# A change to a kernel

A Trainium2 kernel in raw Bass. Each change is traced through the code before it is run; then its result is given, and at the end why.

## The inputs

From the reference program:

~~~python
D_MODEL = 1024
BATCH = 1
SEQ = 256
DEPTH = 2
EPS = 1e-6
MIX_WIDTH = 512
N_BRANCH = 4
RET_HEADS = 4
RET_DK = MIX_WIDTH // RET_HEADS
RET_DV = MIX_WIDTH // RET_HEADS
RET_CHUNK = 128
ROPE_BASE = 10000.0
CONV_CH = MIX_WIDTH
CONV_WIDTH = 31
GMLP_CH = MIX_WIDTH
GMLP_GROUPS = 4
GMLP_GROUP_CH = GMLP_CH // GMLP_GROUPS
GMLP_CHUNK = 128
SWA_HEADS = 8
SWA_KV_HEADS = 2
SWA_GROUP = SWA_HEADS // SWA_KV_HEADS
SWA_HEAD_DIM = MIX_WIDTH // SWA_HEADS
SWA_WINDOW = 128
SWA_BLOCK = 128
REL_BUCKETS = 32
REL_MAX_DIST = 128
D_FF = ((8 * D_MODEL + 3 * 256 - 1) // (3 * 256)) * 256
RET_COLS = 4 * MIX_WIDTH
CONV_COLS = 2 * CONV_CH
GMLP_COLS = 2 * GMLP_CH
SWA_COLS = (SWA_HEADS + 2 * SWA_KV_HEADS) * SWA_HEAD_DIM
GATE_COLS = N_BRANCH * D_MODEL
IN_COLS = RET_COLS + CONV_COLS + GMLP_COLS + SWA_COLS + GATE_COLS
IN_SPLITS = [RET_COLS, RET_COLS + CONV_COLS, RET_COLS + CONV_COLS + GMLP_COLS,
             RET_COLS + CONV_COLS + GMLP_COLS + SWA_COLS]
N_MEM = 256
def setup_inputs(seed=0):
    out = dict(first_inputs(seed))
    for name, value in second_inputs(seed + 1).items():
        if name != "x":
            out[name + "_2"] = value
    return out
def setup_inputs(seed=0):
    import zlib
    import numpy as np
    out = dict(_drawn_inputs(seed))
    spreads = {}
    factors = {'swa_sinks': 5.183,
     'mem_2': 8.0,
     'attn_norm_2': 8.0,
     'ffn_norm_2': 8.0,
     'mem_norm_2': 8.0,
     'w_mem_kv_2': 8.0,
     'conv_b_2': 8.0,
     'a_w_in_2': 3.767,
     'a_gate_b_2': 8.0,
     'a_cmp_pos_2': 8.0,
     'a_cmp_w1_2': 7.925,
     'a_cmp_b1_2': 26.688,
     'a_cmp_w2_2': 6.07,
     'a_cmp_b2_2': 64.0,
     'b_w_in_2': 6.371,
     'kv_norm_2': 27.069,
     'w_kv_shared_2': 3.378,
     'b_fgate_2': 200.0,
     'final_norm_2': 26.299}
    for name, (base, spread) in spreads.items():
        noise = np.random.default_rng([zlib.crc32(name.encode()), seed]).standard_normal(out[name].shape)
        drawn = base * np.exp(spread * noise) if base else spread * noise
        out[name] = __import__('jax').numpy.asarray(drawn.astype(out[name].dtype))
    for name, factor in factors.items():
        out[name] = (out[name] * factor).astype(out[name].dtype)
    return out
~~~

## The kernel

This version passes the check below. Parts that the changes do not touch are left out, as marked.

~~~python
import math
from contextlib import ExitStack
import numpy as np
# ... lines 4 to 9 stand in the diff
P = 128
D_MODEL = 1024
SEQ = 256
NT = SEQ // P
KT = D_MODEL // P
DEPTH = 2
# ... lines 16 to 21 left out
D_FF = 2816
FF_PANELS = D_FF // 256
FF_KT = D_FF // P
# ... lines 25 to 34 left out
SLOTS = 4
AHEAD = 1
SKEW = 512
PRM_LOADS = 16
# ... lines 39 to 44 stand in the diff
              + ["AA", "AA"]
              + ["AD", "AD"]
# ... lines 47 to 56 left out
U_FF = 47
U_DOWN = 69
L_UNITS = 80
def taken(engine, panel):
    return sum(engine in e for e in PANEL_EVAC[:panel + 1])
# ... lines 62 to 65 left out
U2_UP, U2_DOWN = (20, 69), (42, 91)
N2_ATT, N2_FFN, N2_MEM, N2_KV, N2_B1, N2_POS, N2_END = 0, 16, 32, 48, 56, 60, 92
NORM_ATT, NORM_MEM, NORM_FFN, NORM_FINAL = (0, 3), 1, (2, 4), 5
def taken2(engine, panel):
    return sum(engine in e for e in PANEL2_EVAC[:panel + 1])
# ... lines 71 to 108 left out
class Signal:
    def __init__(self, sem, per, ahead=0):
        self.sem, self.per, self.ahead = sem, per, ahead
    def __call__(self, layer, k):
        return self.sem, layer * self.per + (k + self.ahead)
class Chain:
    def __init__(self, engine, sem):
        self.engine, self.sem, self.n = engine, sem, 0
    def link(self, ins):
        self.mark(ins)
        self.engine.wait_ge(self.sem, self.n)
# ... lines 120 to 127 left out
def build(nc, t, out):
    ctx = ExitStack()
# ... lines 130 to 135 stand in the diff
            return Signal(sem(name), per, ahead)
        scratch = nc.dram_tensor("bias_rows", (8, P * SKEW + TRI), F32, kind="Internal").ap()
        const = {}
        for name, shape in [("ident", [P, P]), ("rope_c", [P, NT, P]), ("rope_s", [P, NT, P]),
                            ("decay", [P, 4, TRI]), ("upper", [P, P])]:
            const[name] = sb(name, shape)
# ... lines 142 to 160 stand in the diff
        kTt = zr[:, 1, 0:2, :]
        yr = zr[:, :, 0, :]
# ... lines 163 to 168 left out
        S = sb("S", [P, 8, TRI])
# ... lines 170 to 173 left out
        prm = sb("prm", [P, R_END])
# ... lines 175 to 201 left out
        for name, shape in [("causal", [P, TRI]), ("rope2_c", [P, NT, HD]), ("rope2_s", [P, NT, HD]),
                            ("cmp_ok", [P, NT, N_CMP]), ("cmp_neg", [P, NT, N_CMP]),
                            ("ropec_c", [N_CMP, HD]), ("ropec_s", [N_CMP, HD])]:
# ... lines 205 to 209 left out
        def piece(flat, start, size, pattern=None, **sizes):
            part = flat[:, start:start + size]
            return part.rearrange(pattern, **sizes) if pattern else part
# ... lines 213 to 219 left out
        tmp_flat = tmp[:, :, :].rearrange("p t d -> p (t d)")
        prm2_raw = tmp[0:N2_END, 0, 0:P]
        cv_raw = tmp[0:44, 1, :].rearrange("p (a c) -> p a c", c=P)
        prm2 = sb("prm2", [P, N2_END])
# ... lines 224 to 255 left out
        xf = piece(gates_flat, 4528, 24, "p (t h) -> p t h", t=NT)
        ef = piece(gates_flat, 4552, 24, "p (t h) -> p t h", t=NT)
        nlf = piece(gates_flat, 4576, 24, "p (t h) -> p t h", t=NT)
        dcum = piece(gates_flat, 4600, 24, "p (t h) -> p t h", t=NT)
# ... lines 260 to 266 stand in the diff
        x_in = sem("x_in")
        rel_in = sem("rel_in")
# ... lines 269 to 272 left out
        w_full = [sig(f"w_full{i}", FILL * L_UNITS // SLOTS) for i in range(SLOTS)]
        unit_done = sig("unit_done", L_UNITS)
# ... lines 275 to 281 stand in the diff
        rsc_psum, rsc_ready, ry_psum, ry_stat = sig("rsc_psum", 4), sig("rsc_ready", 4), sig("ry_psum", 1), sig("ry_stat", 1)
        ry_rstd, rya_ready, rya_psum, ysT_ret = sig("ry_rstd", 1), sig("rya_ready", 1), sig("rya_psum", 1), sig("ysT_ret", 1)
        cu_ready, cu_psum, cuT_ready = sig("cu_ready", 1), sig("cu_psum", 1), sig("cuT_ready", 1)
        cv_ready, cv_psum, cv_stat, cv_rstd = sig("cv_ready", 1), sig("cv_psum", 1), sig("cv_stat", 1), sig("cv_rstd", 1)
# ... lines 286 to 288 left out
        sw_sumsq, sw_rstd, sw_norm, sw_psum = sig("sw_sumsq", 1), sig("sw_rstd", 1), sig("sw_norm", 1), sig("sw_psum", 1)
        sw_qT, sw_kT = sig("sw_qT", 1), sig("sw_kT", 1)
        sw_sc, sw_nm, sw_exp, sw_tr, sw_pT = sig("sw_sc", 8), sig("sw_nm", 8), sig("sw_exp", 8), sig("sw_tr", 8), sig("sw_pT", 8)
        sw_o, sw_sink, sw_esink, sy_ready, sy_psum, ysT_swa = (sig("sw_o", 8), sig("sw_sink", 1), sig("sw_esink", 1),
# ... lines 293 to 299 stand in the diff
        z2_a, z2_d = sem("z2_a"), sem("z2_d")
        kvd_ready = sem("kvd_ready")
# ... lines 302 to 310 left out
        cf_za, cf_zd, cf_tr, cf_tap, cf_cv, cf_silu, cf_uT = (sem(n) for n in ("cf_za", "cf_zd", "cf_tr", "cf_tap", "cf_cv", "cf_silu", "cf_uT"))
# ... lines 312 to 320 left out
        w_out2 = t["w_out"].rearrange("l k c -> (l k) c")
        w_ffi2 = t["w_ffn_in"].rearrange("l k c -> (l k) c")
# ... lines 323 to 328 stand in the diff
        def _(sp):
            sp.dma_start(x[:, :, :], t["x"][0].rearrange("(t p) d -> p t d", p=P)).then_inc(x_in, 16)
            for name, tile in const.items():
                sp.dma_start(tile[tuple(slice(None) for _ in tile.shape)], t[name]).then_inc(const_in, 16)
            sp.dma_start(rel[:, :], t["rel_bias"]).then_inc(rel_in, 16)
            def load(layer, n, pieces):
                sp.wait_ge(*unit_done(layer, n + 1))
                for dst, src in pieces:
                    sp.dma_start(dst, src).then_inc(w_full[n % SLOTS].sem, 16)
# ... lines 338 to 346 left out
            with sp.Fori(0, DEPTH) as l:
# ... lines 348 to 384 left out
                def ff_panel(j, n, count):
                    for k0 in (0, 4):
                        m = n + k0 // 4
                        sp.wait_ge(unit_done.sem, count + k0 // 4 + 1)
                        for dst, src in gate_up(m, w_ffi2, l * D_MODEL, k0 * P, j, D_FF):
                            sp.dma_start(dst, src).then_inc(w_full[m % SLOTS].sem, 16)
# ... lines 391 to 409 left out
            for name, r0, pattern in (("attn_norm_2", N2_ATT, "l (r p) -> (l r) p"), ("ffn_norm_2", N2_FFN, "l (r p) -> (l r) p"),
# ... lines 411 to 413 left out
                sp.dma_start(prm2_raw[r0:r0 + src.shape[0], :], src).then_inc(prm2_in, 16)
# ... lines 415 to 421 left out
            def load_ffn(f):
# ... lines 423 to 427 left out
                with sp.Fori(0, (FF_PANELS - 3) // 2) as i:
                    for b in (2, 3):
                        for a in range(2):
                            m = U2_UP[f] + 2 * b + a
                            sp.wait_ge(unit_done.sem, DEPTH * L_UNITS + m + 1 + i * 4)
                            for dst, src in gate_up(m, w_up2, 0, 4 * P * a, i * 2 + b, D_FF):
                                sp.dma_start(dst, src).then_inc(w_full[m % SLOTS].sem, 16)
# ... lines 435 to 456 left out
            sp.wait_ge(*h_ready(DEPTH, NORM_FINAL + 1))
# ... lines 458 to 460 left out
        def _(g):
# ... lines 462 to 471 left out
            def rsqrt(src, dst, n, scale, done):
                g.sem_inc(hold_g, 1)
                ch.link(nc.gpsimd.tensor_scalar(var[:, 0:n], src, scale, EPS, ALU.mult, ALU.add))
                nc.gpsimd.tensor_tensor(dst, var[:, 0:n], half[:, 0:n], ALU.pow).then_inc(done, 1)
# ... lines 476 to 481 stand in the diff
                g.wait_ge(*ry_stat(l, 1))
                rsqrt(mv[:, :, 1], rs8[:, 0:8], 8, 1.0, ry_rstd.sem)
# ... lines 484 to 487 left out
                for s in range(NT):
                    ch.link(nc.gpsimd.tensor_tensor(tmp[:, s, 0:MIX], tmp[:, s, 0:MIX], lng[:, :], ALU.mult))
                    ins = nc.gpsimd.tensor_tensor(tmp[:, s, 0:MIX], tmp[:, s, 0:MIX], lnb[:, :], ALU.add)
                ins.then_inc(gv_ready.sem, 1)
                g.wait_ge(*sw_sumsq(l, 1))
# ... lines 493 to 502 stand in the diff
            tr = nc.tensor.transpose
            pe.wait_ge(const_in, 16 * len(const))
            pe.sem_inc(unit_done.sem, SLOTS)
            pe.sem_inc(ff_tr.sem, AHEAD)
            pe.wait_ge(rel_in, 16)
            mm(T[3][0:8, 0:TRI], rel[:, :], const["bucket"][:, :], start=True, stop=True).then_inc(brow_psum, 1)
# ... lines 509 to 516 left out
            def rows16(src, done):
                for c in range(8):
                    for s in range(NT):
                        ins = turn(T[c // 2], (c % 2) * SEQ + s * P, src, s, c * P)
                    if c % 2:
                        ins.then_inc(done, 1)
            def multiply(banks, act, k0, weights, first, last):
                for s in range(NT):
                    for kk, w in enumerate(weights):
# ... lines 526 to 531 stand in the diff
                def arrived(n):
                    pe.wait_ge(*w_full[n % SLOTS](l, FILL * (n // SLOTS + 1)))
# ... lines 534 to 538 left out
                def half_panel(q, a, act=of_hT):
                    n = end_of(q) - 2 + a
                    banks = banks_of(q)
# ... lines 542 to 555 left out
                rows16(h, hT_psum.sem)
                pe.wait_ge(*hT_a(l, 1))
                pe.wait_ge(*hT_d(l, 1))
# ... lines 559 to 565 left out
                for i in range(4):
                    q_h, k_h = qkT[:, i // 2, (i % 2) * SEQ:(i % 2 + 1) * SEQ], kTt[:, i // 2, (i % 2) * SEQ:(i % 2 + 1) * SEQ]
                    mm(T[i][:, 0:SEQ], k_h[:, 0:P], q_h, start=True, stop=True)
                    mm(T[i][:, SEQ:TRI], k_h[:, P:SEQ], q_h[:, P:SEQ], start=True, stop=True).then_inc(rsc_psum.sem, 1)
# ... lines 570 to 582 left out
                rows8(mix, T[2:4]).then_inc(cu_psum.sem, 1)
# ... lines 584 to 595 left out
                banks = banks_of(q)
# ... lines 597 to 601 left out
                def scores(i):
# ... lines 603 to 607 left out
                    mm(T[0][:, P:TRI], q_h[:, P:SEQ], k_h, start=True, stop=True).then_inc(sw_sc.sem, 1)
# ... lines 609 to 615 left out
                def values(i):
# ... lines 617 to 622 left out
                    mm(T[3][:, cols], p[:, SEQ:TRI], v[1], start=False, stop=True).then_inc(sw_o.sem, 1)
                for u in range(16):
# ... lines 625 to 644 left out
                    if u == 12:
                        pe.wait_ge(*sy_ready(l, 1))
                        rows8(mix, T[0:2]).then_inc(sy_psum.sem, 1)
# ... lines 648 to 653 left out
                for i, b in enumerate(BRANCH_ORDER):
# ... lines 655 to 662 left out
                    for hf in range(2):
                        q = P_BRANCH + 2 * i + hf
                        n = end_of(q) - 1
                        banks = banks_of(q)
# ... lines 667 to 671 left out
                rows16(mix, mixT_psum.sem)
                pe.wait_ge(*mixT_a(l, 1))
                pe.wait_ge(*mixT_d(l, 1))
                panel(P_OUT)
# ... lines 676 to 692 stand in the diff
                        pe.wait_ge(ff_uT.sem, free)
                    for c in range(2):
# ... lines 695 to 707 stand in the diff
                for u in range(FF_KT // 2):
                    n = U_DOWN + u
                    if u == 0:
# ... lines 711 to 725 stand in the diff
                return ring[:, n % SLOTS, 0:k * cols].rearrange("p (k c) -> p k c", k=k)
            def panel2(q, src, cols=512):
# ... lines 728 to 731 left out
                for a in range(2):
# ... lines 733 to 735 left out
                    multiply(G[2 * (q % 2):2 * (q % 2) + 2], lambda k, s: src[:, k, s * P:(s + 1) * P], 4 * a,
                             [w[:, k, :] for k in range(4)], a == 0, a == 1)
            def normed(k):
# ... lines 739 to 745 stand in the diff
            def turn_pair(bank, half_, src, s, c0):
                return tr(bank[:, half_ * SEQ + s * P:half_ * SEQ + (s + 1) * P], src[:, s, c0:c0 + P], ident[:, :])
# ... lines 748 to 753 left out
            def attention(f, row_terms=None):
                jobs = [j for j, job in enumerate(JOBS) if job[0] == f]
                def scores(j):
                    _, kind, i = JOBS[j]
                    bank = T[j % 2]
# ... lines 759 to 771 left out
                    if fgt:
                        n0, n1 = (nlf[:, s, i:i + 1].to_broadcast([P, P]) for s in range(NT))
# ... lines 774 to 786 left out
                def values(j):
# ... lines 788 to 808 left out
                    mm(G[2 + i // 6][:, cols], p[:, SEQ:TRI], v_h[1], start=False, stop=True).then_inc(at_o, 1)
# ... lines 810 to 816 left out
            def out_and_ffn(f):
# ... lines 818 to 821 left out
                panel2(Q_OUT[f], hT)
                panel2(Q_OUT[f] + 1, hT)
# ... lines 824 to 840 stand in the diff
                    if not first:
                        pe.wait_ge(cf_cv, AHEAD + done + j - 1)
                    for b in range(2):
                        for c in range(2):
# ... lines 845 to 876 stand in the diff
                panel2(q, hT)
            normed(NORM_MEM)
            panel2(2, hT)
# ... lines 880 to 891 left out
            for kv in range(2):
# ... lines 893 to 895 left out
                for ht in range(2):
                    for m in range(16):
# ... lines 898 to 900 left out
                        if ht == 1 and m % 8 == 7:
                            ins.then_inc(unit_done.sem, 1)
# ... lines 903 to 992 left out
            mm(T[3][:, N_MIX:2 * N_MIX], upones[:, P:SEQ], nlf[:, 0, :], start=False, stop=True).then_inc(fg_cum, 1)
# ... lines 994 to 998 left out
        def _(act):
# ... lines 1000 to 1006 stand in the diff
                def norm_sums(k):
# ... lines 1008 to 1011 left out
                def norm_T(k, row):
                    for c in range(4):
                        act.wait_ge(*hT_psum(l, 4 * k + c // 2 + 1))
                        ins = copy(hT[:, c, :], T[c // 2][:, (c % 2) * SEQ:(c % 2 + 1) * SEQ],
                                   scale=prm[:, row + c:row + c + 1])
                    ins.then_inc(hT_a.sem, 1)
# ... lines 1018 to 1046 left out
                for c in range(4):
                    ins = copy(ysT[:, 0, c, :], T[c // 2][:, (c % 2) * SEQ:(c % 2 + 1) * SEQ],
                               scale=prm[:, R_GN + c:R_GN + c + 1])
# ... lines 1050 to 1056 left out
                for u in range(16):
# ... lines 1058 to 1061 left out
                    if u == 0:
                        act.wait_ge(*sw_psum(l, 1))
                        copy(swk[:, :, :], T[2][:, :].rearrange("p (c s) -> p c s", c=2),
                             scale=prm[:, R_KG:R_KG + 1]).then_inc(sw_kT.sem, 1)
# ... lines 1066 to 1086 left out
                for c in range(4):
                    ins = copy(ysT[:, 1, c, :], T[c // 2][:, (c % 2) * SEQ:(c % 2 + 1) * SEQ], ACT.Silu,
                               scale=prm[:, R_CG + c:R_CG + c + 1], bias=prm[:, R_CLB + c:R_CLB + c + 1])
                ins.then_inc(ysT_conv.sem, 1)
                for b in range(2):
# ... lines 1092 to 1099 stand in the diff
                        act.wait_ge(ff_u.sem, free)
                    for s in range(NT):
                        ins = copy(sg[:, parity, s, :], G[2 * parity + s][:, 0:256], ACT.Silu)
# ... lines 1103 to 1119 stand in the diff
                else:
                    act.wait_ge(mem_in, 16)
                    act.wait_ge(*h_ready(DEPTH, k))
                    act.wait_ge(*hT_psum(DEPTH, 4 * k))
# ... lines 1124 to 1126 left out
            def norm_T2(k, outs):
                for c in range(4):
                    act.wait_ge(*hT_psum(DEPTH, 4 * k + c // 2 + 1))
                    for dst, row in outs:
                        ins = copy(dst[:, c, :], T[c // 2][:, (c % 2) * SEQ:(c % 2 + 1) * SEQ],
                                   scale=prm2[:, row + c:row + c + 1])
                ins.then_inc(hT_a.sem, 1)
            def take2(q, dst):
                act.wait_ge(*unit_done(DEPTH, SLOTS + U2_PANEL[q] + 2))
                copy(dst, G[2 * (q % 2)][:, 0:dst.shape[-1]]).then_inc(z2_a, 1)
            def pairs(bank):
                return bank[:, :].rearrange("p (c s) -> p c s", s=SEQ)
            def attention_a(f):
                for j, (layer, kind, i) in enumerate(JOBS):
# ... lines 1141 to 1146 left out
                    if kind == "mem":
                        bank = T[j % 2]
# ... lines 1149 to 1156 left out
            def out_and_ffn_a(f):
                for b in range(2):
# ... lines 1159 to 1166 stand in the diff
                    act.wait_ge(unit_done.sem, units + 2 + j * 2)
                    if not first:
                        act.wait_ge(cf_tr, 2 * done + j * 2 - 2)
                    copy(zcv[:, parity, 0, :], G[2 * parity][:, :]).then_inc(cf_za, 1)
                def tap(j, parity, first=False):
                    if not first:
                        act.wait_ge(cf_uT, done + j - 1)
                    for b in range(2):
                        act.wait_ge(cf_tr, 2 * done + j * 2 + 1 + b)
                        for c in range(2):
                            tile = 22 * b + j * 2 + c
                            ins = copy(accv[:, parity, 2 * b + c, :], T[2 * parity + b][:, c * SEQ:(c + 1) * SEQ], ACT.Identity,
                                       scale=cvp[:, f, 2, bass.ds(tile, 1)], bias=cvp[:, f, 3, bass.ds(tile, 1)])
                        ins.then_inc(cf_tap, 1)
# ... lines 1181 to 1202 stand in the diff
            norm_sums2(NORM_MEM, mem, None)
            for q in range(2):
# ... lines 1205 to 1215 left out
            act.wait_ge(*unit_done(DEPTH, SLOTS + U2_CMP + 4))
# ... lines 1217 to 1225 left out
            copy(qT2[:, 2:4, :], pairs(T[1]), scale=HD ** -0.5).then_inc(turn_a, 1)
            act.wait_ge(turn_psum, 3)
            copy(qmT[:, :, :], pairs(T[1]), scale=HD ** -0.5).then_inc(turn_a, 1)
# ... lines 1229 to 1259 left out
        def _(dve):
            v = nc.vector
            ch = Chain(dve, d_chain)
# ... lines 1263 to 1272 stand in the diff
                def take(q, dst):
                    multiplied(end_of(q))
                    v.tensor_copy(dst, G[2 * (q % 2) + 1][:, 0:dst.shape[-1]]).then_inc(z_d.sem, 1)
# ... lines 1276 to 1280 left out
                def norm_T(k, row):
                    for c in range(4, 8):
                        dve.wait_ge(*hT_psum(l, 4 * k + c // 2 + 1))
                        ins = v.tensor_scalar(hT[:, c, :], T[c // 2][:, (c % 2) * SEQ:(c % 2 + 1) * SEQ],
                                              prm[:, row + c:row + c + 1], None, ALU.mult)
                    ins.then_inc(hT_d.sem, 1)
# ... lines 1287 to 1393 left out
                for u in range(16):
# ... lines 1395 to 1401 left out
                    if 1 <= u <= 8:
# ... lines 1403 to 1406 left out
                        dve.sem_inc(hold_d, 1)
                        for a, cols in enumerate((slice(0, P), slice(P, TRI))):
                            ins = v.tensor_tensor_reduce(out=S[:, i, cols], in0=T[0][:, cols], in1=bias[:, i, cols],
                                                         scale=1.0, scalar=sinks[:, i:i + 1], op0=ALU.add, op1=ALU.max,
# ... lines 1411 to 1413 left out
                    if u == 10:
                        ch.link(v.tensor_tensor(es[:, 0:8, :], nm[:, 0:8, :],
                                                sinks[:, :].unsqueeze(2).to_broadcast([P, 8, 2]), ALU.add))
                        dve.sem_inc(sw_sink.sem, 1)
                    if u < 11:
                        taps(3 * u, 3 * u + 3)
                    if u == 11:
# ... lines 1421 to 1431 left out
                        dve.sem_inc(cv_ready.sem, 1)
# ... lines 1433 to 1466 left out
                for hf in range(2):
# ... lines 1468 to 1470 left out
                    for s in range(NT):
                        ins = v.tensor_tensor(x[:, s, cols], x[:, s, cols], G[2 * (q % 2) + s][:, :], ALU.add)
                    ins.then_inc(z_d.sem, 1)
# ... lines 1474 to 1480 stand in the diff
                        dve.wait_ge(ff_tr.sem, free)
                    for s in range(NT):
# ... lines 1483 to 1493 stand in the diff
                        cols = slice(hf * 512, (hf + 1) * 512)
                        ins = v.tensor_tensor(x[:, s, cols], x[:, s, cols], G[2 * s + hf][:, :], ALU.add)
                ins.then_inc(x_new.sem, 1)
                ch.restart()
            def norm_rows2(k, src=x):
                dve.wait_ge(*rstd_ready(DEPTH, k + 1))
# ... lines 1500 to 1502 left out
            def norm_T2(k, outs):
                for c in range(4, 8):
                    dve.wait_ge(*hT_psum(DEPTH, 4 * k + c // 2 + 1))
                    for dst, row in outs:
                        ins = v.tensor_scalar(dst[:, c, :], T[c // 2][:, (c % 2) * SEQ:(c % 2 + 1) * SEQ],
                                              prm2[:, row + c:row + c + 1], None, ALU.mult)
                ins.then_inc(hT_d.sem, 1)
            def take2(q, dst):
                dve.wait_ge(*unit_done(DEPTH, SLOTS + U2_PANEL[q] + 2))
                v.tensor_copy(dst, G[2 * (q % 2) + 1][:, 0:dst.shape[-1]]).then_inc(z2_d, 1)
# ... lines 1513 to 1534 left out
            def attention_d(f):
                jobs = [j for j, job in enumerate(JOBS) if job[0] == f]
                def maxima(j):
                    _, kind, i = JOBS[j]
                    bank, p = T[j % 2], S4[:, j % 4, :]
# ... lines 1540 to 1549 left out
                    else:
                        for s, cols in enumerate((slice(0, P), slice(P, TRI))):
                            ins = v.tensor_tensor_reduce(out=p[:, cols], in0=bank[:, cols], in1=c2["causal"][:, cols],
                                                         scale=1.0, scalar=-3e38, op0=ALU.add, op1=ALU.max,
# ... lines 1554 to 1587 left out
            def out_and_ffn_d(f):
# ... lines 1589 to 1592 left out
                for hf in range(2):
                    q = Q_OUT[f] + hf
                    dve.wait_ge(*unit_done(DEPTH, SLOTS + U2_PANEL[q] + 2))
                    cols = slice(hf * 512, (hf + 1) * 512)
                    for s in range(NT):
                        ins = v.tensor_tensor(x[:, s, cols], x[:, s, cols], G[2 * (q % 2) + s][:, :], ALU.add)
                    ins.then_inc(z2_d, 1)
# ... lines 1600 to 1606 stand in the diff
                    dve.wait_ge(unit_done.sem, units + 2 + j * 2)
                    if not first:
                        dve.wait_ge(cf_tr, 2 * done + j * 2 - 2)
                    v.tensor_copy(zcv[:, parity, 1, :], G[2 * parity + 1][:, :]).then_inc(cf_zd, 1)
                def conv(j, parity):
                    ch.restart()
                    mark = [0] * 4
                    for k in (1, 0):
                        for a in range(4):
                            b, c = a // 2, a % 2
                            if k == 1 and c == 0:
                                dve.wait_ge(cf_tap, 2 * done + j * 2 + 1 + b)
# ... lines 1619 to 1623 left out
                            ins = v.scalar_tensor_tensor(acc, T[2 * parity + b][:, c * SEQ:(c + 1) * SEQ - d],
                                                         cvp[:, f, k, bass.ds(tile, 1)], acc, ALU.mult, ALU.add)
                            mark[a] = ch.mark(ins)
                    dve.wait_ge(ch.sem, ch.n)
# ... lines 1628 to 1635 stand in the diff
                take_up(2, 0)
                conv(1, 1)
# ... lines 1638 to 1650 left out
                dve.wait_ge(*unit_done(DEPTH, SLOTS + U2_DOWN[f] + FF_KT // 2))
# ... lines 1652 to 1694 left out
            for kv in range(2):
                for g2 in range(2):
                    base = u2[:, 2 * kv + g2, :]
# ... lines 1698 to 1798 left out
~~~

## The check

Each version is built for the chip and then run in the instruction-level simulator with its race detector on. The run must end, and the outputs must be finite and agree with the reference within bounds. A version can fail by a data race, a semaphore race, a deadlock, NaN or inf, wrong values, a read of memory that it has not written, or a refusal by the build. The simulator fills memory that was never written with NaN and refuses most reads of bytes that still belong to an earlier tile.

## Change 1, to the kernel above

~~~diff
--- before.py
+++ after.py
@@ -4,6 +4,7 @@
 import concourse.bass as bass
 from concourse import mybir
 F32 = mybir.dt.float32
+F32R = mybir.dt.float32r
 ALU = mybir.AluOpType
 ACT = mybir.ActivationFunctionType
 AX = mybir.AxisListType
@@ -39,6 +40,9 @@
 SLOT_W = 2048
 LOADS = 2
 FILL = 16 * LOADS
+HALF_W = SLOT_W // 2
+HI_SLOTS = 4
+FFN_UNITS = 3 * FF_PANELS
 R_N1, R_GN, R_CB, R_CG, R_CLB, R_BS, R_N2, R_QG, R_KG, R_END = 0, 8, 12, 16, 20, 24, 28, 36, 37, 38
 PANEL_EVAC = (["AD", "AD", "AD", "AA"]
               + ["AD", "AA"]
@@ -130,6 +134,9 @@
     with ctx:
         def sb(name, shape):
             return ctx.enter_context(nc.sbuf_tensor(name, shape, F32))
+        def under(name, shape):
+            with nc.sbuf_tensor(name, shape, F32R) as tensor:
+                return tensor
         def sem(name):
             return ctx.enter_context(nc.semaphore(name))
         def sig(name, per, ahead=0):
@@ -142,19 +149,24 @@
         ident, decay, upper = const["ident"], const["decay"], const["upper"]
         x = sb("x", [P, NT, D_MODEL])
         h = sb("h", [P, NT, D_MODEL])
+        hT_lo = under("hT_lo", [P, KT, SEQ])
         hT = sb("hT", [P, KT, SEQ])
+        w_lo = under("w_lo", [P, SLOTS, SLOT_W])
         ring = sb("ring", [P, SLOTS, SLOT_W])
         tmp = sb("tmp", [P, NT, D_MODEL])
+        w_hi = under("w_hi", [P, HI_SLOTS, HALF_W])
         zr = sb("zr", [P, NT, 4, MIX])
         zc = sb("zc", [P, NT, 2, MIX])
+        hT_hi = under("hT_hi", [P, KT, SEQ])
         zg = sb("zg", [P, NT, 2, MIX])
         zs = sb("zs", [P, NT, 768])
+        uT_hi = under("uT_hi", [P, FF_KT, SEQ])
         gates = sb("gates", [P, NT, 4, D_MODEL])
         gates_flat = gates[:, :, :, :].rearrange("p t n d -> p (t n d)")
-        uT = gates_flat[:, 0:FF_KT * SEQ].rearrange("p (f s) -> p f s", s=SEQ)
         const["bucket"] = gates_flat[0:32, 6656:6656 + TRI]
         const["window"] = gates_flat[0:8, 7040:7040 + TRI]
         vrow = gates_flat[0:8, 7808:7808 + TRI]
+        uT_lo = under("uT_lo", [P, FF_KT, SEQ])
         ysT = sb("ysT", [P, 4, 4, SEQ])
         mix = sb("mix", [P, NT, D_MODEL])
         qkT = zr[:, 0, 0:2, :]
@@ -260,7 +272,7 @@
         upones = piece(gates_flat, 4624, SEQ)
         rsums = piece(gates_flat, 4896, 48, "p (a h t) -> p a h t", a=2, t=NT)
         zcv = piece(zc_flat, 0, 2048, "p (a t c) -> p a t c", a=2, t=NT)
-        accv = piece(mix[:, :, :].rearrange("p t d -> p (t d)"), 0, 2048, "p (a c s) -> p a c s", a=2, c=4)
+        accv = piece(tmp_flat, 0, 2048, "p (a c s) -> p a c s", a=2, c=4)
         G = [ctx.enter_context(nc.psum_tensor(f"G{i}", [P, 512], F32)) for i in range(4)]
         T = [ctx.enter_context(nc.psum_tensor(f"T{i}", [P, 512], F32)) for i in range(4)]
         const_in = sem("const_in")
@@ -275,7 +287,8 @@
         prm_in = sig("prm_in", 16 * PRM_LOADS)
         prm_psum, prm_ready = sig("prm_psum", 1), sig("prm_ready", 1)
         x_new, sumsq, rstd_ready, h_ready = sig("x_new", 2), sig("sumsq", 2), sig("rstd_ready", 2), sig("h_ready", 2)
-        hT_psum, hT_a, hT_d = sig("hT_psum", 8), sig("hT_a", 2), sig("hT_d", 2)
+        hT_psum, hT_a, hT_d = sig("hT_psum", 8), sig("hT_a", 1), sig("hT_d", 2)
+        hT_hi_ready = sig("hT_hi_ready", KT)
         z_a = sig("z_a", taken("A", 99))
         z_d = sig("z_d", taken("D", 99))
         rot_ready, rqk_psum, qT_ready, kT_ready = sig("rot_ready", 1), sig("rqk_psum", 4), sig("qT_ready", 1), sig("kT_ready", 1)
@@ -293,7 +306,9 @@
                                                                sig("sy_ready", 1), sig("sy_psum", 1), sig("ysT_swa", 1))
         mixT_psum, mixT_a, mixT_d = sig("mixT_psum", 4), sig("mixT_a", 1), sig("mixT_d", 1)
         ff_sg, ff_u, ff_tr, ff_uT = [sig(n, FF_PANELS, AHEAD) for n in ("ff_sg", "ff_u", "ff_tr", "ff_uT")]
-        ff_o = sig("ff_o", 1)
+        ff_hi = sig("ff_hi", FF_PANELS, AHEAD)
+        w_hi_ready, w_lo_ready = sem("w_hi_ready"), sem("w_lo_ready")
+        first_used = sem("first_used")
         d_chain, a_chain, g_chain = sem("d_chain"), sem("a_chain"), sem("g_chain")
         c2_in, mem_in, prm2_in, hold_d, hold_g = sem("c2_in"), sem("mem_in"), sem("prm2_in"), sem("hold_d"), sem("hold_g")
         prm2_psum, prm2_ready = sem("prm2_psum"), sem("prm2_ready")
@@ -323,6 +338,10 @@
         w_ffo2 = t["w_ffn_out"].rearrange("l k c -> (l k) c")
         def rows(w, r0, k, c0, w_cols):
             return w[bass.ds(r0, k * P), :].rearrange("(k p) c -> p k c", p=P)[:, :, bass.ds(c0, w_cols)]
+        def hi_half(n, b):
+            return w_hi[:, (2 * n + b) % HI_SLOTS, :]
+        def half_of(buffer, n, b):
+            return buffer[:, n % SLOTS, b * HALF_W:(b + 1) * HALF_W]
         def slot(i, k):
             return ring[:, i % SLOTS, :].rearrange("p (k c) -> p k c", k=k)
         @block.sync
@@ -476,6 +495,18 @@
             def norm(layer, k):
                 g.wait_ge(*sumsq(layer, k + 1))
                 rsqrt(ss[:, :], rstd[:, :], NT, 1.0 / D_MODEL, rstd_ready.sem)
+            def split_lo(n, before):
+                for b in range(2):
+                    g.wait_ge(w_hi_ready, before + b + 1)
+                    g.sem_inc(hold_g, 1)
+                    nc.gpsimd.tensor_tensor(half_of(w_lo, n, b), half_of(ring, n, b), hi_half(n, b).bitcast(F32),
+                                            ALU.subtract).then_inc(w_lo_ready, 1)
+            def ffn_lo(n0, start):
+                with g.Fori(0, (FFN_UNITS - 2) // 4) as i:
+                    for u in range(2, 6):
+                        split_lo(n0 + u, start + i * 8 + 2 * u)
+                for u in range(2 + (FFN_UNITS - 2) // 4 * 4, FFN_UNITS):
+                    split_lo(n0 + u, start + 2 * u)
             g.wait_ge(half_ready, 1)
             with g.Fori(0, DEPTH) as l:
                 norm(l, 0)
@@ -493,10 +524,20 @@
                 rsqrt(ssw[:, 0:20], rs8[:, 0:20], 20, 1.0 / HD, sw_rstd.sem)
                 g.wait_ge(*cv_stat(l, 1))
                 rsqrt(mv[:, 0:2, 1], rs8[:, 0:2], 2, 1.0, cv_rstd.sem)
+                for u in range(2):
+                    split_lo(U_FF + u, l * (2 * FFN_UNITS) + 2 * u)
                 norm(l, 1)
+                ffn_lo(U_FF, l * (2 * FFN_UNITS))
                 ch.restart()
             for k in range(NORM_FINAL + 1):
+                if k in NORM_FFN:
+                    f = NORM_FFN.index(k)
+                    start = (DEPTH + f) * 2 * FFN_UNITS
+                    for u in range(2):
+                        split_lo(U2_UP[f] + u, start + 2 * u)
                 norm(DEPTH, k)
+                if k in NORM_FFN:
+                    ffn_lo(U2_UP[f], start)
         @block.tensor
         def _(pe):
             mm = nc.tensor.matmul
@@ -526,6 +567,31 @@
                         ins = mm(banks[s][:, 0:w.shape[-1]], act(k0 + kk, s), w,
                                  start=first and kk == 0, stop=last and kk == len(weights) - 1)
                 ins.then_inc(unit_done.sem, 1)
+            def three(bank, act, k, s, hi, lo, first, last):
+                a_hi, a_lo = (a[:, k, s * P:(s + 1) * P] for a in act)
+                mm(bank, a_hi, hi, start=first, stop=False)
+                mm(bank, a_hi, lo, start=False, stop=False)
+                return mm(bank, a_lo, hi, start=False, stop=last)
+            def multiply_split(banks, n, before, k0, first, last):
+                for b in range(2):
+                    pe.wait_ge(w_lo_ready, before + b + 1)
+                    for s in range(NT):
+                        for kk in range(2):
+                            cols = slice(kk * 512, (kk + 1) * 512)
+                            ins = three(banks[s][:, :], (hT_hi, hT_lo), k0 + 2 * b + kk, s,
+                                        hi_half(n, b)[:, cols], half_of(w_lo, n, b)[:, cols],
+                                        first and b + kk == 0, last and b + kk == 2)
+                    ins.then_inc(unit_done.sem if b else first_used, 1)
+            def down_unit(n, u, before):
+                for b in range(2):
+                    k = 2 * u + b
+                    pe.wait_ge(w_lo_ready, before + b + 1)
+                    for s in range(NT):
+                        for hf in range(2):
+                            cols = slice(hf * 512, (hf + 1) * 512)
+                            ins = three(G[2 * s + hf][:, :], (uT_hi, uT_lo), k, s, hi_half(n, b)[:, cols],
+                                        half_of(w_lo, n, b)[:, cols], k == 0, k == FF_KT - 1)
+                    ins.then_inc(unit_done.sem if b else first_used, 1)
             def of_hT(k, s):
                 return hT[:, k, s * P:(s + 1) * P]
             with pe.Fori(0, DEPTH) as l:
@@ -676,17 +742,12 @@
                 panel(P_OUT + 1)
                 pe.wait_ge(*h_ready(l, 2))
                 rows16(h, hT_psum.sem)
-                pe.wait_ge(*hT_a(l, 2))
                 pe.wait_ge(*hT_d(l, 2))
-                def ff_panel(parity, n, fill, j):
+                def ff_panel(parity, n, halves, j):
                     if j is not None:
                         pe.wait_ge(ff_u.sem, j)
                     for a in range(2):
-                        m = n + a
-                        pe.wait_ge(w_full[m % SLOTS].sem, fill + FILL * ((n + a) // SLOTS))
-                        w = slot(m, 4)
-                        multiply(G[2 * parity:2 * parity + 2], of_hT, 4 * a, [w[:, k, :] for k in range(4)],
-                                 a == 0, a == 1)
+                        multiply_split(G[2 * parity:2 * parity + 2], n + a, halves + 2 * a, 4 * a, a == 0, a == 1)
                 def ff_turn(parity, done, free):
                     pe.wait_ge(ff_u.sem, done)
                     if free is not None:
@@ -695,13 +756,13 @@
                         for s in range(NT):
                             ins = turn(T[parity], c * SEQ + s * P, uu[:, parity, :, :], s, c * P)
                     ins.then_inc(ff_tr.sem, 1)
-                layer_fill = l * (FILL * L_UNITS // SLOTS) + FILL
+                start = l * (2 * FFN_UNITS)
                 panels_before = l * FF_PANELS + AHEAD
-                ff_panel(0, U_FF, layer_fill, None)
+                ff_panel(0, U_FF, start, None)
                 with pe.Fori(0, FF_PANELS // 2) as i:
-                    ff_panel(1, U_FF + 2, layer_fill + i * FILL, panels_before + i * 2)
+                    ff_panel(1, U_FF + 2, start + i * 8 + 4, panels_before + i * 2)
                     ff_turn(0, panels_before + i * 2 + 1, panels_before + i * 2)
-                    ff_panel(0, U_FF + 4, layer_fill + i * FILL, panels_before + i * 2 + 1)
+                    ff_panel(0, U_FF + 4, start + i * 8 + 8, panels_before + i * 2 + 1)
                     ff_turn(1, panels_before + i * 2 + 2, panels_before + i * 2)
                 ff_turn(0, panels_before + FF_PANELS, panels_before + FF_PANELS - 1)
                 pe.wait_ge(*ff_u(l, FF_PANELS))
@@ -711,15 +772,7 @@
                         pe.wait_ge(*ff_uT(l, FF_PANELS - 1))
                     if u == FF_KT // 2 - 1:
                         pe.wait_ge(*ff_uT(l, FF_PANELS))
-                    arrived(n)
-                    w = slot(n, 2)
-                    for s in range(NT):
-                        for kk in range(2):
-                            for hf in range(2):
-                                k = 2 * u + kk
-                                ins = mm(G[2 * s + hf][:, :], uT[:, k, s * P:(s + 1) * P],
-                                         w[:, kk, hf * 512:(hf + 1) * 512], start=k == 0, stop=k == FF_KT - 1)
-                    ins.then_inc(unit_done.sem, 1)
+                    down_unit(n, u, start + 2 * (U_DOWN - U_FF + u))
             def arrived2(n):
                 pe.wait_ge(*w_full[n % SLOTS](DEPTH, FILL * (n // SLOTS + 1)))
             def unit2(n, k, cols):
@@ -739,7 +792,8 @@
                 pe.wait_ge(*h_ready(DEPTH, k + 1))
                 rows16(h, hT_psum.sem)
             def have_hT(k):
-                pe.wait_ge(*hT_a(DEPTH, k + 1))
+                if k not in NORM_FFN:
+                    pe.wait_ge(*hT_a(DEPTH, sum(i not in NORM_FFN for i in range(k + 1))))
                 pe.wait_ge(*hT_d(DEPTH, k + 1))
             def twice(cols):
                 return cols.unsqueeze(1).to_broadcast([P, 2, HD])
@@ -824,17 +878,13 @@
                 normed(NORM_FFN[f])
                 have_hT(NORM_FFN[f])
                 done = f * FF_PANELS
-                def up(j, parity, n, count):
+                def up(j, parity, n, halves):
                     pe.wait_ge(cf_za, done + j - 1)
                     pe.wait_ge(cf_zd, done + j - 1)
-                    up_units(parity, n, count)
-                def up_units(parity, n, count):
+                    up_units(parity, n, halves)
+                def up_units(parity, n, halves):
                     for a in range(2):
-                        m = n + a
-                        pe.wait_ge(w_full[m % SLOTS].sem, count + FILL * (m // SLOTS + 1))
-                        w = slot(m, 4)
-                        multiply(G[2 * parity:2 * parity + 2], of_hT, 4 * a, [w[:, k, :] for k in range(4)],
-                                 a == 0, a == 1)
+                        multiply_split(G[2 * parity:2 * parity + 2], n + a, halves + 2 * a, 4 * a, a == 0, a == 1)
                 def channels(j, parity, first=False):
                     pe.wait_ge(cf_za, done + j + 1)
                     pe.wait_ge(cf_zd, done + j + 1)
@@ -845,32 +895,24 @@
                             for s in range(NT):
                                 ins = turn(T[2 * parity + b], c * SEQ + s * P, zcv[:, parity, :, :], s, (2 * b + c) * P)
                         ins.then_inc(cf_tr, 1)
-                base = DEPTH * FILL * L_UNITS // SLOTS
+                start = (DEPTH + f) * 2 * FFN_UNITS
                 n = U2_UP[f]
-                up_units(0, n, base)
-                up_units(1, n + 2, base)
+                up_units(0, n, start)
+                up_units(1, n + 2, start + 4)
                 channels(0, 0, True)
                 with pe.Fori(0, (FF_PANELS - 3) // 2) as i:
-                    up(i * 2 + 2, 0, n + 4, base + i * FILL)
+                    up(i * 2 + 2, 0, n + 4, start + 8 + i * 8)
                     channels(i * 2 + 1, 1)
-                    up(i * 2 + 3, 1, n + 6, base + i * FILL)
+                    up(i * 2 + 3, 1, n + 6, start + 12 + i * 8)
                     channels(i * 2 + 2, 0)
-                up(10, 0, n + 20, base)
+                up(10, 0, n + 20, start + 40)
                 channels(9, 1)
                 channels(10, 0)
                 for u in range(FF_KT // 2):
                     if u == 0 or u >= 8:
                         pe.wait_ge(cf_uT, done + (8 if u == 0 else u + 1))
                     n = U2_DOWN[f] + u
-                    arrived2(n)
-                    w = slot(n, 2)
-                    for s in range(NT):
-                        for kk in range(2):
-                            for hf in range(2):
-                                k = 2 * u + kk
-                                ins = mm(G[2 * s + hf][:, :], uT[:, k, s * P:(s + 1) * P],
-                                         w[:, kk, hf * 512:(hf + 1) * 512], start=k == 0, stop=k == FF_KT - 1)
-                    ins.then_inc(unit_done.sem, 1)
+                    down_unit(n, u, start + 2 * (2 * FF_PANELS + u))
             normed(NORM_ATT[0])
             have_hT(NORM_ATT[0])
             for q in range(2):
@@ -1000,7 +1042,18 @@
             def copy(dst, src, func=ACT.Copy, **more):
                 return nc.scalar.activation(dst, src, func, **more)
             act.sem_inc(ff_sg.sem, AHEAD)
-            act.sem_inc(ff_uT.sem, AHEAD)
+            act.sem_inc(ff_hi.sem, AHEAD)
+            def split_hi(n, filled, used=None, done=None):
+                act.wait_ge(w_full[n % SLOTS].sem, filled)
+                for b in range(2):
+                    if used is not None:
+                        act.wait_ge(unit_done.sem if b else first_used, done if b else used)
+                    copy(hi_half(n, b), half_of(ring, n, b)).then_inc(w_hi_ready, 1)
+            def norm_hi(layer, k, gains, row, before):
+                for c in range(KT):
+                    act.wait_ge(*hT_psum(layer, 4 * k + c // 2 + 1))
+                    copy(hT_hi[:, c, :], T[c // 2][:, (c % 2) * SEQ:(c % 2 + 1) * SEQ],
+                         scale=gains[:, row + c:row + c + 1]).then_inc(hT_hi_ready.sem, 1)
             with act.Fori(0, DEPTH) as l:
                 def multiplied(n):
                     act.wait_ge(*unit_done(l, SLOTS + n))
@@ -1092,8 +1145,18 @@
                     act.wait_ge(*mixT_psum(l, b + 1))
                     ins = copy(hT[:, 2 * b:2 * b + 2, :], T[b][:, :].rearrange("p (c s) -> p c s", c=2), scale=0.5)
                 ins.then_inc(mixT_a.sem, 1)
+                layer_fill = l * (FILL * L_UNITS // SLOTS)
+                def ff_split(u, more=0):
+                    n = U_FF + u
+                    if u < 2:
+                        split_hi(n, layer_fill + FILL * (n // SLOTS + 1))
+                        return
+                    split_hi(n, layer_fill + more * (FILL // SLOTS) + FILL * (n // SLOTS + 1),
+                             l * FFN_UNITS + more + (u - 1), l * L_UNITS + more + (SLOTS + n - 1))
+                ff_split(0)
+                ff_split(1)
                 norm_sums(1)
-                norm_T(1, R_N2)
+                norm_hi(l, 1, prm, R_N2, 0)
                 def ff_silu(parity, units, free):
                     act.wait_ge(unit_done.sem, units)
                     if free is not None:
@@ -1103,17 +1166,25 @@
                     ins.then_inc(ff_sg.sem, 1)
                 def ff_take(parity, done, j):
                     act.wait_ge(ff_tr.sem, done)
-                    copy(uT[:, bass.ds(j * 2, 2), :], T[parity][:, :].rearrange("p (c s) -> p c s", c=2)
-                         ).then_inc(ff_uT.sem, 1)
+                    copy(uT_hi[:, bass.ds(j * 2, 2), :], T[parity][:, :].rearrange("p (c s) -> p c s", c=2)
+                         ).then_inc(ff_hi.sem, 1)
                 units = l * L_UNITS + (SLOTS + U_FF)
                 before = l * FF_PANELS + AHEAD
+                ff_split(2)
+                ff_split(3)
                 ff_silu(0, units + 2, None)
                 with act.Fori(0, FF_PANELS // 2) as i:
+                    ff_split(4, i * 4)
+                    ff_split(5, i * 4)
                     ff_silu(1, units + i * 4 + 4, before + i * 2)
                     ff_take(0, before + i * 2 + 1, i * 2)
+                    ff_split(6, i * 4)
+                    ff_split(7, i * 4)
                     ff_silu(0, units + i * 4 + 6, before + i * 2 + 1)
                     ff_take(1, before + i * 2 + 2, i * 2 + 1)
                 ff_take(0, before + FF_PANELS, FF_PANELS - 1)
+                for u in range(2 * FF_PANELS + 2, FFN_UNITS):
+                    ff_split(u)
             def norm_sums2(k, src, new):
                 if new:
                     act.wait_ge(*x_new(DEPTH, new))
@@ -1159,8 +1230,18 @@
                     act.wait_ge(oT_psum, 4 * f + b + 1)
                     ins = copy(hT[:, 2 * b:2 * b + 2, :], pairs(T[b]))
                 ins.then_inc(oT_a, 1)
+                def up_split(u, more=0):
+                    n = U2_UP[f] + u
+                    filled = FILL * (DEPTH * L_UNITS // SLOTS + n // SLOTS + 1)
+                    if u < 2:
+                        split_hi(n, filled)
+                        return
+                    split_hi(n, more * (FILL // SLOTS) + filled, more + ((DEPTH + f) * FFN_UNITS + u - 1),
+                             more + (DEPTH * L_UNITS + SLOTS + n - 1))
+                up_split(0)
+                up_split(1)
                 norm_sums2(NORM_FFN[f], x, 2 + 2 * f)
-                norm_T2(NORM_FFN[f], [(hT, N2_FFN + 8 * f)])
+                norm_hi(DEPTH, NORM_FFN[f], prm2, N2_FFN + 8 * f, 8 * f)
                 done = f * FF_PANELS
                 units = DEPTH * L_UNITS + SLOTS + U2_UP[f]
                 def take_up(j, parity, first=False):
@@ -1181,22 +1262,34 @@
                 def silu(j, parity):
                     act.wait_ge(cf_cv, AHEAD + done + j + 1)
                     copy(accv[:, parity, 0:2, :], accv[:, parity, 0:2, :], ACT.Silu).then_inc(cf_silu, 1)
+                up_split(2)
+                up_split(3)
                 take_up(0, 0, True)
+                up_split(4)
+                up_split(5)
                 take_up(1, 1, True)
                 tap(0, 0, True)
+                up_split(6)
+                up_split(7)
                 take_up(2, 0)
                 tap(1, 1, True)
                 silu(0, 0)
                 with act.Fori(0, (FF_PANELS - 3) // 2) as i:
+                    up_split(8, i * 4)
+                    up_split(9, i * 4)
                     take_up(i * 2 + 3, 1)
                     tap(i * 2 + 2, 0)
                     silu(i * 2 + 1, 1)
+                    up_split(10, i * 4)
+                    up_split(11, i * 4)
                     take_up(i * 2 + 4, 0)
                     tap(i * 2 + 3, 1)
                     silu(i * 2 + 2, 0)
                 tap(10, 0)
                 silu(9, 1)
                 silu(10, 0)
+                for u in range(2 * FF_PANELS + 2, FFN_UNITS):
+                    up_split(u)
             norm_sums2(NORM_ATT[0], x, 1)
             act.wait_ge(prm2_ready, 1)
             norm_T2(NORM_ATT[0], [(hT, N2_ATT)])
@@ -1263,10 +1356,18 @@
             dve.wait_ge(x_in, 16)
             dve.sem_inc(x_new.sem, 1)
             dve.sem_inc(ff_u.sem, AHEAD)
+            dve.sem_inc(ff_uT.sem, AHEAD)
             dve.sem_inc(cf_cv, AHEAD)
             dve.wait_ge(brow_psum, 1)
             v.tensor_tensor(vrow[:, :], T[3][0:8, 0:TRI], const["window"][:, :], ALU.add).then_inc(brow_ready, 1)
             dve.wait_ge(const_in, 16 * len(const))
+            def norm_lo(layer, k, gains, row, before):
+                for c in range(KT):
+                    dve.wait_ge(*hT_hi_ready(layer, before + c + 1))
+                    ins = v.scalar_tensor_tensor(hT_lo[:, c, :], T[c // 2][:, (c % 2) * SEQ:(c % 2 + 1) * SEQ],
+                                                 gains[:, row + c:row + c + 1], hT_hi[:, c, :].bitcast(F32),
+                                                 ALU.mult, ALU.subtract)
+                ins.then_inc(hT_d.sem, 1)
             with dve.Fori(0, DEPTH) as l:
                 def multiplied(n):
                     dve.wait_ge(*unit_done(l, SLOTS + n))
@@ -1474,7 +1575,7 @@
                 dve.wait_ge(*z_d(l, taken("D", P_OUT + 1)))
                 dve.sem_inc(x_new.sem, 1)
                 norm_rows(1)
-                norm_T(1, R_N2)
+                norm_lo(l, 1, prm, R_N2, 0)
                 def ff_hidden(parity, done, free):
                     dve.wait_ge(ff_sg.sem, done)
                     if free is not None:
@@ -1483,11 +1584,18 @@
                         ins = v.tensor_tensor(uu[:, parity, s, :], sg[:, parity, s, :],
                                               G[2 * parity + s][:, 256:512], ALU.mult)
                     ins.then_inc(ff_u.sem, 1)
+                def ff_lo(parity, done, j):
+                    dve.wait_ge(ff_hi.sem, done)
+                    v.tensor_tensor(uT_lo[:, bass.ds(j * 2, 2), :], T[parity][:, :].rearrange("p (c s) -> p c s", c=2),
+                                    uT_hi[:, bass.ds(j * 2, 2), :].bitcast(F32), ALU.subtract).then_inc(ff_uT.sem, 1)
                 before = l * FF_PANELS + AHEAD
                 ff_hidden(0, before + 1, None)
                 with dve.Fori(0, FF_PANELS // 2) as i:
                     ff_hidden(1, before + i * 2 + 2, before + i * 2)
+                    ff_lo(0, before + i * 2 + 1, i * 2)
                     ff_hidden(0, before + i * 2 + 3, before + i * 2 + 1)
+                    ff_lo(1, before + i * 2 + 2, i * 2 + 1)
+                ff_lo(0, before + FF_PANELS, FF_PANELS - 1)
                 multiplied(L_UNITS)
                 for s in range(NT):
                     for hf in range(2):
@@ -1600,7 +1708,7 @@
                 dve.wait_ge(z2_d, taken2("D", Q_OUT[f] + 1))
                 dve.sem_inc(x_new.sem, 1)
                 norm_rows2(NORM_FFN[f])
-                norm_T2(NORM_FFN[f], [(hT, N2_FFN + 8 * f)])
+                norm_lo(DEPTH, NORM_FFN[f], prm2, N2_FFN + 8 * f, 8 * f)
                 done = f * FF_PANELS
                 units = DEPTH * L_UNITS + SLOTS + U2_UP[f]
                 def take_up(j, parity, first=False):
@@ -1628,8 +1736,10 @@
                     dve.sem_inc(cf_cv, 1)
                 def hidden(j, parity):
                     dve.wait_ge(cf_silu, done + j + 1)
-                    v.tensor_tensor(uT[:, bass.ds(j * 2, 2), :], accv[:, parity, 0:2, :], accv[:, parity, 2:4, :],
-                                    ALU.mult).then_inc(cf_uT, 1)
+                    u, hi = accv[:, parity, 0:2, :], uT_hi[:, bass.ds(j * 2, 2), :]
+                    ch.link(v.tensor_tensor(u, u, accv[:, parity, 2:4, :], ALU.mult))
+                    ch.link(v.tensor_copy(hi, u))
+                    v.tensor_tensor(uT_lo[:, bass.ds(j * 2, 2), :], u, hi.bitcast(F32), ALU.subtract).then_inc(cf_uT, 1)
                 take_up(0, 0, True)
                 take_up(1, 1, True)
                 conv(0, 0)
~~~

### Trace

1. The hunks in order.
 - F32R, HALF_W=1024, HI_SLOTS=4 and FFN_UNITS=33 are added.
 - `under` opens and closes an F32R tensor, so it shares bytes with what is allocated next: hT_lo/hT, w_lo/ring, w_hi/zr, hT_hi/zg, uT_hi/gates, uT_lo/ysT+mix.
 - accv moves from mix to tmp.
 - hT_a becomes one per layer. hT_hi_ready, ff_hi, w_hi_ready, w_lo_ready and first_used are new; ff_o goes.
 - GpSimd gains split_lo and ffn_lo.
 - PE gains three, multiply_split and down_unit, and loses its FFN waits on w_full.
 - ACT gains split_hi and norm_hi; ff_take now writes uT_hi.
 - DVE gains norm_lo and ff_lo; hidden becomes three instructions.

2. Sizes of the overlays, in floats. w_lo is 4*2048=8192, equal to ring. w_hi is 4*1024=4096, equal to zr (2*4*512). hT_hi is 8*256=2048, equal to zg. uT_hi is 5632, inside gates (8192) and at the old uT's address. uT_lo is 5632 over ysT (4096) and then 1536 of mix (2048). The permanent allocation does not grow, and none of these runs past its hosts.

3. Operand rules. GpSimd touches only ring, w_hi and w_lo, all SBUF. norm_lo takes one tensor input from PSUM and hT_hi from SBUF; ff_lo is the same. Matmul operands are F32R on both sides, each written as F32R by ACT, DVE or GpSimd, and the outputs are 512 fp32, one bank. No illegal operand is visible.

4. Layout of a half. A gate/up slot is k=4 by 512, so half b holds k=2b and 2b+1, and `kk * 512` picks each. A down slot is k=2 by 1024, so half b is k=2u+b. `first and b + kk == 0` is true only at (0,0), and `b + kk == 2` only at (1,1). In `three` only hi*hi carries start and only lo*hi carries stop. For down, start goes to each of the four G banks at k=0 and stop at k=21. Sums are complete apart from lo*lo, which is small.

5. w_hi reuse. Half index (2n+b)%4 repeats after two units. For u=2, ACT waits first_used >= l*33+1 and unit_done >= l*80+4+n-1, which is unit n-2 finished. In the layer loop at i=4, `ff_split(6, 16)` is u=22: it needs first_used l*33+21 and unit u=20 done. PE computes that in `ff_panel(0, U_FF + 4, ...)` at i=4, before anything that depends on unit 22. The tail covers u=24..32. Counts agree.

6. w_full values. `more * (FILL // SLOTS)` is 4i*8=32i, one FILL per four units. Can the ring be refilled under the split? The loader waits for unit_done of unit n-4, and PE finishes that only after w_lo_ready, hence after ACT and GpSimd. The in-place subtraction reads and writes identical elements, and w_hi_ready follows ACT's read of the same half. This is ordered.

7. GpSimd counts. Layer start is l*66; a split of u waits 2u+b+1. The loop runs (31)//4=7 trips over u=2..29, then 30..32. The second part starts at (2+f)*66, with U2_DOWN=U2_UP+22. PE's values are start+0, i*8+4 and i*8+8; for the second part 0, 4, 8+8i, 12+8i and 40; down starts at 44. All match.

8. Deadlock in the layer. ACT does splits 0,1 before norm_sums(1); they need loads gated by units 43 and 44, and PE has mixT_a already. GpSimd does its two before norm(l,1), so rstd follows. Splits 4,5 at i=0 need panel 1, which PE issues with ff_u at its prior value. Splits 6,7 need panel 2, which follows ff_turn(0), fed by silu(0), already issued. DVE's ff_lo(0) needs ff_take(0), which ACT issues before splits 6,7. PE's turn at the next trip waits ff_uT before+2, which ff_lo(1) supplies. No cycle appears.

9. Deadlock in the second part. Splits 2..7 need panels 0, 1 and 2; panel 2 needs cf_za/cf_zd at 1 and channels(0), which take_up(0) permits. At i=3, splits 20,21 need panel 9, which needs eight takes. Splits 22,23 need panel 10, after channels(8) and nine takes, all issued earlier by ACT. It advances.

10. hT signals. hT_a is now raised by norm 0 in a layer, and by k=0,1,3 later; `sum(i not in NORM_FFN ...)` gives 1,2,3. hT_hi_ready is l*8+c+1 and then 16+8f+c+1. PE waits only hT_d after an FFN norm, yet DVE waited for every hi chunk, so hT_hi is covered as well.

11. PSUM in norm_hi/norm_lo. DVE may read chunk 0 of T[0] while ACT reads chunk 1 of T[0]. Is that a conflict? The Trainium skill's PSUM page says simultaneous ACT and DVE reads of one bank and quadrant collide on silicon. No line orders them: hT_hi_ready(1) releases DVE and ACT goes on at once. Both are reads, so no byte is changed; whether the simulator's detector counts reads against reads is not shown. The earlier code kept ACT on T[0..1] and DVE on T[2..3]. This is the real risk.

12. T writes. ff_turn's free wait uses ff_uT, now raised by DVE after ACT's read via ff_hi, so both readers are finished. For G, DVE and ACT roles are unchanged.

13. hidden. The product is written in place and linked, then copied to hi and linked, then the lo write raises cf_uT. tap of the same parity waits `cf_uT, done + j - 1`, so accv is free. conv restarts the chain with all links awaited; restart's body is left out.

14. Alias lifetimes in the layer. w_hi overwrites zr after mixT_psum, when retention is consumed; ysT and mix are consumed by branch panels and rows16(mix) before ff_lo. hT_lo lands on hT after P_OUT, since norm_rows follows z_d. Next-layer writers of zr, ysT, mix and hT follow x_new. Who holds zr, zg, ysT, mix and tmp across FFN f=0 in the second part, and where sg and uu lie, stands in left-out lines; nothing printed conflicts.

15. Weighing. Counts, overlays, waits and arithmetic close. The riskiest new access is the shared read of T[c // 2] by ACT and DVE, closed only as far as both are reads and `hT_hi_ready` orders the data. Second are unseen tenants of the overlaid buffers. The forecast is a pass, with a data race as the main alternative.

Verdict before the run: it passes the check (chance of passing: 70 in 100).

### Result

The version failed with a data race.

~~~text
PsumBankConflict: PSUM bank conflict (core 0): DVE READ(T0) and the earlier Activation READ(T0) both use PSUM bank 4, partitions 0-31, and nothing orders them: the earlier instruction is Activation instruction #88 and engine DVE is only synchronized with Activation instructions through #87.
Prior Instruction I-6061 : ACT Activation wait:S[hT_psum]>=R[Activation_tmp_5967] out=[dt.float32r@hT_hi_set+256:[[2048, 128], [1, 256]]] in=[dt.float32@T0_set+256:[[512, 128], [1, 256]], 0, dt.float32@prm_set+29:[[38, 128], [1, 1]], 0] func=ActivationFunctionType.Copy  update:S[hT_hi_ready]++1
Current Instruction I-7854 : DVE TensorScalarPtr wait:S[hT_hi_ready]>=R[DVE_tmp_7467] out=[dt.float32r@hT_lo_set:[[2048, 128], [1, 256]]] in=[dt.float32@T0_set:[[512, 128], [1, 256]], dt.float32@prm_set+28:[[38, 128], [1, 1]], dt.float32@hT_hi_set:[[2048, 128], [1, 256]]] op0=AluOpType.mult reverse0=False op1=AluOpType.subtract reverse1=False apply_transpose=False is_tensor_scalar_addr=False is_scalar_tensor_tensor=True is_tensor_tensor_scan=False negate_second_output=False 
~~~

## Trying a fix

Step 11 found this fault. DVE, synchronized only through Activation #87, reads T0+0 (I-7854) while Activation #88 reads T0+256 (I-6061). The wait `before + c + 1` releases a bank half-read; `norm_lo` must count both `norm_hi` chunks of that bank, which also mends both second-part calls.

~~~diff
--- before.py
+++ after.py
@@ -1364,5 +1364,5 @@
             def norm_lo(layer, k, gains, row, before):
                 for c in range(KT):
-                    dve.wait_ge(*hT_hi_ready(layer, before + c + 1))
+                    dve.wait_ge(*hT_hi_ready(layer, before + c // 2 * 2 + 2))
                     ins = v.scalar_tensor_tensor(hT_lo[:, c, :], T[c // 2][:, (c % 2) * SEQ:(c % 2 + 1) * SEQ],
                                                  gains[:, row + c:row + c + 1], hT_hi[:, c, :].bitcast(F32),
~~~

The wait becomes 2, 2, 4, 4, 6, 6, 8, 8 past the base, so ACT has left T[c // 2] before DVE enters it. ACT waits for nothing from DVE inside `norm_hi` and supplies all eight increments, so no cycle arises, and no space or total changes. The main risk is a later fault that the run had not reached: tenants of w_hi, uT_lo or accv in left-out lines, or the chain use in `hidden`. Chance of passing: 75 in 100.

The patched version passed the check.

The run confirms that no reported fault is left in the simulator; the patched version was not run on a chip. The patch cures the fault: DVE enters a bank only after ACT's second read of it. What goes is the overlap of DVE's even chunk with ACT's odd chunk in one bank, which was the fault itself; DVE can still work one bank behind ACT. The forecast's risks in left-out lines did not show.

## Why change 1 failed

The deciding rule is that two engines may not access one PSUM bank and quadrant at once, reads against reads included. The PSUM page of the Trainium skill states it, and the check enforces it. Before the change, `norm_T` gave ACT chunks 0 to 3 and DVE chunks 4 to 7, so they never shared a bank.

A chip is at risk too. The page measured `PSUM_COLLISION` and mostly wrong data for overlapping ScalarE and VectorE reads. DVE is released just as ACT can begin chunk 1. How often they would overlap here was not measured.

The trace in hindsight. Step 11 found the pair and the missing order, then went wrong with "Both are reads, so no byte is changed; whether the simulator's detector counts reads against reads is not shown." It let the absence of a write count towards a pass, although the same step had named the collision on silicon. The page that it cites includes reads against reads and reports mostly wrong data.

Step 15 repeated the error: it called this the riskiest access, yet counted it as closed as far as both sides are reads and `hT_hi_ready` orders the data, and forecast a pass. That semaphore ordered `hT_hi`, not the bank. The printed `norm_hi` and `norm_lo`, run for c=0 and c=1, were enough.

The counts in steps 5, 7, 8 and 9 recount correctly.

To carry over. When a change lets two engines access one PSUM bank and quadrant, reads against reads included, check that a wait orders each access of one against each access of the other, or keep them on different banks or quadrants. Where one engine is released behind the other chunk by chunk, and the first waits for nothing from the second, the count must cover every chunk that the first still has to access in that bank and quadrant before the second enters it.
